# A change to a kernel

A Trainium2 kernel in Tile for eight cores. Each change is traced through the code before it is run; then its result is given, and at the end why.

## The inputs

From the reference program:

~~~python
D_MODEL = 1024
BATCH = 1
SEQ = 512
DEPTH = 2
EPS = 1e-6
N_BRANCH = 3
BRANCH_W = 1024
W_A = BRANCH_W
LRU_BLOCKS = 4
LRU_BLOCK = W_A // LRU_BLOCKS
CONV_W = 4
LRU_C = 8.0
W_B = BRANCH_W
RWKV_HEAD = 64
RWKV_HEADS = W_B // RWKV_HEAD
DECAY_LORA = 64
ICLR_LORA = 64
RWKV_GN_EPS = 64e-5
W_C = BRANCH_W
RET_HEADS = 4
RET_HEAD = W_C // RET_HEADS
RET_CHUNK = 128
ROPE_BASE = 10000.0
RET_GN_EPS = 1e-5
B_COLS = 4 * W_B + DECAY_LORA + ICLR_LORA
C_COLS = 4 * W_C
OFF_GA = W_A
OFF_B = 2 * W_A
OFF_C = OFF_B + B_COLS
OFF_M = OFF_C + C_COLS
N_IN = OFF_M + N_BRANCH * D_MODEL
kernel_name = "hybrid_rglru_rwkv7_retention_gated_merge"
_drawn_inputs = setup_float32
def setup_float32(seed: int = 0) -> dict:
    key = jax.random.key(0)
    ks = jax.random.split(key, 22)
    f32 = jnp.float32
    nrm = lambda k, shp: jax.random.normal(k, shp, f32)
    a_c = jax.random.uniform(ks[8], (DEPTH, W_A), f32, 0.9, 0.999)
    a_base = a_c ** (1.0 / LRU_C)
    return {
        "x": nrm(ks[0], (BATCH, SEQ, D_MODEL)),
        "norm_w": 1.0 + 0.02 * nrm(ks[1], (DEPTH, D_MODEL)),
        "w_in": nrm(ks[2], (DEPTH, D_MODEL, N_IN)) * D_MODEL ** -0.5,
        "b_merge": 0.02 * nrm(ks[3], (DEPTH, N_BRANCH * D_MODEL)),
        "conv_w": nrm(ks[4], (DEPTH, CONV_W, W_A)) * CONV_W ** -0.5,
        "conv_b": 0.02 * nrm(ks[5], (DEPTH, W_A)),
        "lru_gate_w": nrm(ks[6], (DEPTH, 2, LRU_BLOCKS, LRU_BLOCK, LRU_BLOCK)) * LRU_BLOCK ** -0.5,
        "lru_gate_b": 0.02 * nrm(ks[7], (DEPTH, 2, W_A)),
        "lru_lambda": jnp.log(a_base) - jnp.log1p(-a_base),
        "shift_mu": jax.random.uniform(ks[9], (DEPTH, B_COLS), f32),
        "decay_w0": jax.random.uniform(ks[10], (DEPTH, W_B), f32, -6.0, -1.0),
        "decay_w2": nrm(ks[11], (DEPTH, DECAY_LORA, W_B)) * 0.5 * DECAY_LORA ** -0.5,
        "iclr_a0": 0.1 * nrm(ks[12], (DEPTH, W_B)),
        "iclr_a2": nrm(ks[13], (DEPTH, ICLR_LORA, W_B)) * ICLR_LORA ** -0.5,
        "k_k": 0.85 + 0.05 * nrm(ks[14], (DEPTH, W_B)),
        "k_a": 1.0 + 0.05 * nrm(ks[15], (DEPTH, W_B)),
        "r_k": 0.1 * nrm(ks[16], (DEPTH, RWKV_HEADS, RWKV_HEAD)),
        "lnx_w": 1.0 + 0.02 * nrm(ks[17], (DEPTH, W_B)),
        "lnx_b": 0.02 * nrm(ks[18], (DEPTH, W_B)),
        "w_branch": nrm(ks[19], (DEPTH, N_BRANCH, BRANCH_W, D_MODEL)) * BRANCH_W ** -0.5,
        "w_out": nrm(ks[20], (DEPTH, D_MODEL, D_MODEL)) * D_MODEL ** -0.5,
        "final_norm_w": 1.0 + 0.02 * nrm(ks[21], (D_MODEL,)),
    }
def setup_float32(seed=0):
    import zlib
    import numpy as np
    out = dict(_drawn_inputs(seed))
    spreads = {}
    factors = {'b_merge': 8.0,
     'lru_gate_b': 41.992,
     'decay_w2': 6.686,
     'iclr_a0': 4.282,
     'k_k': 3.674,
     'k_a': 2.769,
     'lnx_w': 8.0,
     'lnx_b': 7.979,
     'final_norm_w': 7.553}
    for name, (base, spread) in spreads.items():
        noise = np.random.default_rng([zlib.crc32(name.encode()), seed]).standard_normal(out[name].shape)
        drawn = base * np.exp(spread * noise) if base else spread * noise
        out[name] = __import__('jax').numpy.asarray(drawn.astype(out[name].dtype))
    for name, factor in factors.items():
        out[name] = (out[name] * factor).astype(out[name].dtype)
    return out
def setup_inputs():
    return {k: jnp.asarray(v).astype(jnp.bfloat16) for k, v in setup_float32(0).items()}
~~~

## The kernel

This version passes the check below. Parts that the changes do not touch are left out, as marked.

~~~python
import math
import numpy as np
import ml_dtypes
import concourse.bass as bass
from concourse import mybir
BF = mybir.dt.bfloat16
F32 = mybir.dt.float32
I32 = mybir.dt.int32
A = mybir.ActivationFunctionType
O = mybir.AluOpType
ALL = ("core_a", "core_b", "hbm")
GROUPS = [list(range(8))]
D = 1024
L = 2
DB = {"hh", "S", "U0", "U1", "T0", "T1", "KR", "kh", "bb", "p_v", "p_r", "kp2", "EL", "em2", "PC", "p_k", "An", "tg", "thm0", "thm1", "thm2", "rkp", "sc", "kkn", "Vt", "tmB", "tmH", "W1", "W2", "G", "Nn", "QT", "yb"}
NSEG = 2
T = 512 // NSEG
RT = T // 8
NT = T // 128
NU = 2 * NT
OFF_GA = 1024
OFF_B = 2048
# ... lines 23 to 45 left out
def _consts():
# ... lines 47 to 53 left out
    def add(name, arr):
        nonlocal off
        cols[name] = (off, arr.shape[1])
        parts.append(arr.astype(np.float32))
        off += arr.shape[1]
    add("ident", np.eye(128))
    blk = (j // 64 == i // 64).astype(np.float32)
# ... lines 61 to 86 left out
class _Plan:
    def __init__(self):
        self.clk = dict(v=0.0, s=0.0, g=0.0, p=0.0, d=0.0)
# ... lines 90 to 97 left out
    def key(ap):
# ... lines 99 to 110 left out
    def run(self, op):
        t0 = self.start(op)
# ... lines 113 to 117 left out
        self.clk[op.eng] = t1
# ... lines 119 to 132 left out
    def engine(self, e, n):
        plan = self
        class E:
            def __getattr__(self, name):
                f = getattr(e, name)
                def call(*a, **k):
# ... lines 139 to 160 left out
                    return op if plan.defer else plan.run(op)
                return call
        return E()
def kernel(tc, ins, outs):
    nc = tc.nc
# ... lines 166 to 172 stand in the diff
    plan = _Plan()
    v, s, g, pe = (plan.engine(e, n_) for e, n_ in ((nc.vector, "v"), (nc.scalar, "s"), (nc.gpsimd, "g"), (nc.tensor, "p")))
    out = outs[0]
    from contextlib import ExitStack, contextmanager
    es = ExitStack()
    with es:
        wp = es.enter_context(tc.sbuf_pool(name="wp", bufs=1))
        kp = es.enter_context(tc.sbuf_pool(name="kp", bufs=1))
        sp = es.enter_context(tc.sbuf_pool(name="sp", bufs=2))
        gp = es.enter_context(tc.sbuf_pool(name="gp", bufs=2))
# ... lines 183 to 187 left out
        def ptile(tag, shape=None, dt=F32):
# ... lines 189 to 197 left out
        def big(shape=None, dt=F32, reads=1):
            return gtile("f", shape, dt, reads)
        def sm(shape=None, dt=F32, reads=1):
            return gtile("rw", shape, dt, reads)
        def rt(shape=None, dt=F32, reads=1):
            return gtile("f", shape, dt, reads)
        def ro(shape=None, dt=F32, reads=1):
            return gtile("f", shape, dt, reads)
        def wk(name, shape=None, dt=BF, bufs=None):
            kw = {"bufs": bufs if bufs is not None else (2 if name in DB or name[:2] in ("sa", "xa") else 1)}
            return sp.tile(shape or [128, T], dt, name=name, tag=name, **kw)
        def dma(o, i, eng=None):
            if eng is None:
                plan.clk["d"] = max(plan.clk["d"], 2.0) + (0.78 if o.shape[-1] >= 256 else 1.46) * int(np.prod(o.shape)) / 131072
                plan.ready[plan.key(o)] = plan.clk["d"] + 2
            return (eng or nc.sync).dma_start(out=o, in_=i)
# ... lines 214 to 220 stand in the diff
            return cst[:, o:o + n]
        pnw = kp.tile([24, 128], BF, name="pnw")
        dma(pnw[0:16, :], ins["norm_w"][:, :].rearrange("l (k p) -> (l k) p", p=128), nc.scalar)
        dma(pnw[16:24, :], ins["final_norm_w"][:].rearrange("(k p) -> k p", p=128), nc.scalar)
        prm = kp.tile([128, 128], BF, name="prm")
# ... lines 226 to 229 left out
        def addp(name, src, n=1, lay=True):
            nonlocal row
            if lay:
                for l in range(L):
                    pcol["%s%d" % (name, l)] = row + l * n
            else:
                pcol[name] = row
            tot = n * L if lay else n
# ... lines 238 to 244 stand in the diff
        pcol["mu0"], pcol["mu1"] = row, row + 4
        for l in range(L):
            pspec.append((row, 4, smu[l, 0:4096].rearrange("(j c) -> j c", j=4)[:, own]))
            row += 4
        addp("muL", smu[:, 4096:4224])
        addp("rk", ins["r_k"][:, :, :].rearrange("l h c -> l (h c)"))
        addp("lw", ins["lnx_w"][:, :])
        addp("lb", ins["lnx_b"][:, :])
# ... lines 253 to 261 stand in the diff
        W = []
        rmask = kp.tile([128, 512], BF, name="rmask")
        csq = kp.tile([128, 2, NSEG, 128], BF, name="csq")
        pend = []
        def hold(o, i_):
            pend.append((o, i_))
        def flush(n=None, dep=None):
            n = len(pend) if n is None else n
            for _ in range(min(n, len(pend))):
                o, i_ = pend.pop(0)
                if dep is not None:
                    plan.clk["d"] = max(plan.clk["d"], plan.clk["p"])
                d_ = dma(o, i_)
                if dep is not None:
                    tc.add_manual_dep(d_.ins, dep.ins.name, mybir.DependencyInfo(mybir.DependencyClass.Sync, mybir.DependencyReason.DATA), reason="pace loads")
# ... lines 277 to 292 stand in the diff
            d["w2a2"] = t
# ... lines 294 to 313 stand in the diff
            def ld2(name, width, src):
                t = wp.tile([128, 8, width], BF, name=name, tag=name)
                hold(t[:], src)
# ... lines 317 to 323 stand in the diff
            d["rq"] = ld2("rq", 256, wv[:, :, bass.ds(OFF_C + half * 256, 256)])
            d["rk"] = ld2("rk", 256, wv[:, :, bass.ds(OFF_C + 1024 + half * 256, 256)])
            d["rv"] = ld2("rv", 256, wv[:, :, bass.ds(OFF_C + 2048 + half * 256, 256)])
        def gates(l):
            d = W[l]
            wv = ins["w_in"][l].rearrange("(k p) n -> p k n", p=128)
# ... lines 330 to 334 left out
        def late(l):
            d = W[l]
            wv = ins["w_in"][l].rearrange("(k p) n -> p k n", p=128)
            t = wp.tile([128, 24, 128], BF, name="wb", tag="wb")
            for n in (2, 0, 1):
                hold(t[:, n * 8:n * 8 + 8, :], ins["w_branch"][l, n].rearrange("(k p) c -> p k c", p=128))
            d["wb"] = t
            t = wp.tile([128, 8, 1024], BF, name="wo", tag="wo")
            wov = ins["w_out"][l].rearrange("(k p) c -> p k c", p=128)
            for k in range(0, 8, 2):
# ... lines 345 to 350 stand in the diff
        late(0)
        flush(4)
        for i_, (r0, n, src) in enumerate(pspec):
            dma(prm[r0:r0 + n, :], src, (nc.gpsimd, nc.scalar)[i_ % 2])
        def bc(ap, shape):
            return ap.to_broadcast(shape)
        def rsqrt(x, n, op, c, name, out_dt=BF):
# ... lines 358 to 372 left out
        def allgather(dst, src, pat):
            cc, recv = opened[0], opened[1].pop(0)
            inc = cc.remote_dma_broadcast_einops(dst, src, remote_sem=recv, **pat)
            cc.wait_inc(recv, inc, acquire=[dst])
            plan.clk["g"] = max(plan.clk["g"], plan.at(src))
            d0 = max(plan.clk["d"], plan.at(src) + 0.5)
            plan.clk["d"] = d0 + 1.456 * plan.size(src) * (1 if "rearrange" in pat else 8) / 524288
            plan.put(dst, plan.clk["d"] + (1.0 if "rearrange" in pat else 0.6))
        opened = [None, []]
        def opencc(outs_):
            @contextmanager
            def f():
                with tc.collective(replica_groups=GROUPS, shared_outs=outs_, sems=len(outs_)) as cc:
                    opened[0], opened[1] = cc, list(cc.sems)
                    yield
            return f()
# ... lines 389 to 402 left out
        def new_h():
            return gp.tile([128, 8, 8, RT], BF, name="hT", tag="hT", bufs=3)
        lastw = [None]
        def new_wl():
            return gp.tile([128, 8, RT], F32, name="wlT", tag="wlT", bufs=3)
        def ensure(wt):
            while any(plan.key(o_) == plan.key(wt[:]) for o_, _ in pend):
                flush(1, pmm[0])
        def send_h(l, sg, hT, wlT):
            hm = gp.tile([128, 8, RT], BF, name="hm", tag="hm")
            yield from norm_rows(sg, 8 * l, hm[:])
            allgather(hT[:], hm[:], dict(repeat="R p k t -> S p k R t"))
            ensure(W[l]["wl"])
            pl = yield from ro([128, RT])
            for k in range(8):
                yield pe.matmul(pl[:], lhsT=W[l]["wl"][:, k, :], rhs=hm[:, k, :], start=(k == 0), stop=(k == 7))
            wlo = wk("wlo", [128, RT], F32, bufs=2)
            lastw[0] = yield s.copy(wlo[:], pl[:])
# ... lines 421 to 427 stand in the diff
            fl = flags[l, sg] = set()
            fp = flags.get((l, sg - 1))
            seq = l * NSEG + sg - 1
            fq = flags.get((seq // NSEG, seq % NSEG))
            def turn(name):
                while fq is not None and name not in fq:
                    yield None
            def after(*names):
# ... lines 436 to 442 stand in the diff
                early(1)
            cy = carry[l]
            first = sg == 0
            t0 = sg * T
            def proj(wt, lo=0, al=None, reads=1):
                ensure(wt)
                p = yield from (al or big)([128, T], reads=reads)
                for k in range(8):
                    mm = yield pe.matmul(p[:], lhsT=wt[:, k, lo:lo + 128], rhs=hT[:, k, :, :].rearrange("p r t -> p (r t)"), start=(k == 0), stop=(k == 7))
                return p
            def projq(wt, reads=2):
                ensure(wt)
                p = yield from big([128, 2, 128], reads=reads)
                for e in range(2):
                    for k in range(8):
                        rhs = hT[:, k, bass.ds(par * 4, 4), :].rearrange("p r t -> p (r t)")
                        yield pe.matmul(p[:, e, :], lhsT=wt[:, k, e * 128:e * 128 + 128], rhs=rhs, start=(k == 0), stop=(k == 7))
                return p
# ... lines 461 to 476 left out
            def spread(rn_, heads, al=sm):
                pb = yield from al([128, T])
                for tt in range(NT):
                    for h in range(heads):
                        n_ = 128 // heads
                        c_ = tt * heads + h
                        yield pe.matmul(pb[h * n_:h * n_ + n_, tt * 128:(tt + 1) * 128], lhsT=bc(rn_[:, c_:c_ + 1], [128, n_]), rhs=C("ident"), start=True, stop=True)
                return pb
            def got(nm):
                while nm not in bx:
                    yield None
# ... lines 488 to 502 stand in the diff
                z = yield from sm([128, T])
                yield pe.matmul(z[:], lhsT=w["w2a2"][0:64, :], rhs=tw[:], start=True, stop=True)
                za = yield from sm([128, T])
                yield pe.matmul(za[:], lhsT=w["w2a2"][64:128, :], rhs=wla[64:128, :], start=True, stop=True)
                thd = wk("thd", None, F32)
                yield s.activation(thd[:], z[:], A.Tanh, scale=0.5, bias=px("hw0", l))
                thA = wk("thA")
                yield s.activation(thA[:], za[:], A.Tanh, scale=0.5, bias=px("ha0", l))
                ldc = wk("ldc", None, F32)
                yield v.tensor_scalar(ldc[:], thd[:], -0.5 * DECAY_C, -0.5 * DECAY_C, O.mult, O.add)
                Lc = wk("Lc", None, F32)
                yield v.tensor_tensor_scan(Lc[:], C("rst"), ldc[:], 0.0, O.mult, O.add)
                EL = wk("EL", [128, NT, 130], BF)
                yield v.memset(EL[:, :, 1:2], 1.0)
                Lc3 = Lc[:].rearrange("p (n t) -> p n t", n=NT)
                yield s.activation(EL[:, :, 2:130], Lc3, A.Exp)
                em2 = wk("em2")
                yield s.activation(em2[:], Lc[:], A.Exp, scale=-1.0, bias=cbias[:, 0:1])
                PC = wk("PC", [128, NT], F32)
                yield s.activation(PC[:], Lc3[:, :, 127], A.Exp)
                bx["dec"] = EL, em2, PC, thA
            def th_x():
# ... lines 525 to 540 left out
                pv = yield from sm([128, NT, 128])
# ... lines 542 to 552 left out
            def th_b():
                kp2 = yield from got("kp2")
                rx = yield from got("rx")
                vx = yield from got("vx")
                rkp = wk("rkp")
                yield v.tensor_tensor(rkp[:], rx[:], kp2[:], O.mult)
                yield from turn("R")
                yield from inited()
                pbn = yield from sm([128, T])
                yield pe.matmul(pbn[:], lhsT=RKM[l][:], rhs=rkp[:], start=True, stop=True)
                bon = wk("bon")
                yield v.tensor_tensor(bon[:], pbn[:], vx[:], O.mult)
                tg = yield from got("tg")
                yield v.scalar_tensor_tensor(bon[:], bon[:], px("hlb", l), tg[:], O.add, O.mult)
                bx["btg"] = bon
            def th_r():
# ... lines 569 to 680 left out
                for tt in range(NT):
# ... lines 682 to 684 left out
                    S = cy.get("S")
# ... lines 686 to 714 left out
                rv = yield from rsqrt(pvs[:], NU, O.add, 64 * 64e-5, "yv")
                yield v.tensor_tensor(yw[:], yw[:], (yield from spread(rv, 2))[:], O.mult)
                btg = yield from got("btg")
                ysb = gp.tile([128, T], BF, name="ysb", tag="ysb")
                yield v.tensor_tensor(ysb[:], yw[:], btg[:], O.add)
                fl.add("R")
                yield from sends()
                allgather(YT["B"][:], ysb[:], dict(repeat="R p t -> S p R t"))
                fl.add("YB")
# ... lines 724 to 735 stand in the diff
                    while key not in w:
                        yield None
                    pg_ = yield from (projq if key == "rg" else proj)(w[key], reads=2)
                    pg_ = pg_[:].rearrange("p e t -> p (e t)") if key == "rg" else pg_[:]
                    tg = wk(nm)
                    yield s.activation(tg[:], pg_, A.Tanh, scale=0.5)
                    yield v.scalar_tensor_tensor(tg[:], tg[:], 1.0, pg_, O.add, O.mult)
# ... lines 743 to 748 stand in the diff
            def th_c():
                yield from turn("C")
                while "rq" not in w:
                    yield None
                def rot(xb, cs, sn, n, dst):
                    mc = wk("mcr", [128, 2, T])
                    ms = wk("msr", [128, 2, T])
                    cs = cs.unsqueeze(1).to_broadcast([128, 2, n])
                    sn = sn.unsqueeze(1).to_broadcast([128, 2, n])
                    yield v.tensor_tensor(mc[:, :, 0:n], xb[:, :, 0:n], cs, O.mult)
                    yield v.tensor_tensor(ms[:, :, 0:n], xb[:, :, 0:n], sn, O.mult)
                    yield v.tensor_tensor(dst[:, 0, :], mc[:, 0, 0:n], ms[:, 1, 0:n], O.subtract)
                    yield v.tensor_tensor(dst[:, 1, :], mc[:, 1, 0:n], ms[:, 0, 0:n], O.add)
                qT = wk("qT", [128, 2, 128])
# ... lines 763 to 803 stand in the diff
                yield s.copy(ob[:], po[:])
                pvs = yield from rt([128, 1])
                for e in range(2):
                    yield pe.matmul(pvs[:], lhsT=osq[:, e, :], rhs=C("ones")[:, 0:1], start=(e == 0), stop=(e == 1))
                rv = yield from rsqrt(pvs[:], 1, O.add, 256e-5, "ov")
                pb = yield from rt([128, 128])
                yield pe.matmul(pb[:], lhsT=bc(rv[:, 0:1], [128, 128]), rhs=C("ident"), start=True, stop=True)
                yield v.tensor_tensor(ob[:], ob[:], bc(pb[:].unsqueeze(1), [128, 2, 128]), O.mult)
                tg = yield from got("tgc")
                ysc = gp.tile([128, T], BF, name="ysc", tag="ysc")
                yield v.scalar_tensor_tensor(ysc[:], ob[:].rearrange("p e t -> p (e t)"), 8.0, tg[:], O.mult, O.mult)
                fl.add("C")
                yield from sends()
                allgather(YT["C"][:], ysc[:], dict(repeat="R p t -> S p R t"))
                fl.add("YC")
            def th_a():
                yield from turn("A")
# ... lines 821 to 851 stand in the diff
                av = wk("av", None, F32)
                yield s.activation(av[:], th[0][:], A.Exp, scale=px("c2", l), bias=px("c2", l))
                tu = wk("tu", None, F32)
                yield s.activation(tu[:], th[0][:], A.Tanh, scale=px("nc2", l), bias=px("nc2", l))
                m2 = wk("m2", None, F32)
                yield s.activation(m2[:], av[:], A.Square)
                yield v.scalar_tensor_tensor(m2[:], m2[:], 1.0, tu[:], O.add, O.mult)
                yield s.activation(m2[:], m2[:], A.Sqrt)
# ... lines 860 to 866 stand in the diff
                yield v.tensor_tensor_scan(hh[:], av[:], bi[:], 0.0 if first else cy["hh"][:, T - 1:T], O.mult, O.add)
                cy["hh"] = hh
                fl.add("hh")
                tg = yield from got("tga")
                ysa = gp.tile([128, T], BF, name="ysa", tag="ysa")
                yield v.tensor_tensor(ysa[:], hh[:], tg[:], O.mult)
                fl.add("A")
# ... lines 874 to 876 left out
            def th_m():
                yield from turn("M")
                yield from inited()
                while "pm" not in w:
                    yield None
                thm = bx["thm"] = []
                for n in range(3):
                    p = yield from proj(w["pm"][n])
                    t_ = wk("thm%d" % n)
                    yield s.activation(t_[:], p[:], A.Tanh, scale=0.5, bias=px("hbm", l, n))
                    thm.append(t_)
                if l == 0 and sg == NSEG - 1:
# ... lines 889 to 895 stand in the diff
                mg = []
                todo = [2, 0, 1]
                while todo:
                    here = [n_ for n_ in todo if "Y" + "ABC"[n_] in fl]
                    if not here or "M" not in fl:
# ... lines 901 to 904 left out
                    Y = YT["ABC"[n]]
# ... lines 906 to 917 left out
                MT = YT["MT"]
# ... lines 919 to 925 left out
                if l + 1 < L:
                    WL[l + 1, sg] = YT["wl"]
                    yield from send_h(l + 1, sg, YT["next"], YT["wl"])
                    H[l + 1, sg] = YT["next"]
                    if sg == NSEG - 1:
                        late(1)
                else:
                    FO = YT["next"]
                    yield from finish(sg, FO)
# ... lines 935 to 941 stand in the diff
            po = yield from ro([128, 2, 128], BF)
            for k in range(8):
                q = 32 * (k // 2)
                yield pe.transpose(po[q:q + 32, k % 2, :], fm[:, k, :], C("ident"))
            fo = kp.tile([128, 256], BF, name="xr_fo", tag="xr")
            yield v.tensor_copy(fo[:], po[:].rearrange("p k c -> p (k c)"))
            allgather(FO[:], fo[:], dict(repeat="R p f -> S p R f"))
        hs_ = [new_h() for sg in range(NSEG)]
# ... lines 950 to 975 left out
        def now(gen_):
            r_ = None
            while True:
# ... lines 979 to 982 left out
        xw0, xw1 = wk("rtmp", [128, 8, RT], F32), wk("mcr", [128, 8, RT], F32)
        for sg, xw in enumerate((xw0, xw1)):
            v.tensor_tensor(xw[:], xT[:, :, sg * RT:(sg + 1) * RT], bc(PN[:, 0:8].unsqueeze(2), [128, 8, RT]), O.mult)
# ... lines 986 to 992 stand in the diff
                hm = gp.tile([128, 8, RT], BF, name="hm", tag="hm")
                v.tensor_tensor(hm[:], xw[:], bc(rs0[:, cs_].unsqueeze(1), [128, 8, RT]), O.mult)
                allgather(hs_[sg][:], hm[:], dict(repeat="R p k t -> S p k R t"))
                hms.append(hm)
                H[0, sg] = hs_[sg]
            heat(*[512] * 7)
            for sg in range(NSEG):
# ... lines 1000 to 1004 left out
                wli = s.copy(wlo[:], pl[:])
                allgather(wls_[sg][:], wlo[:], dict(repeat="R p t -> S p R t"))
                WL[0, sg] = wls_[sg]
        heat(512)
        pt = ptile("f", [128, 128], BF)
        pe.transpose(pt[:], prm[:], C("ident"))
        P = kp.tile([128, 128], F32, name="P")
        v.tensor_copy(P[:], pt[:])
        heat(*[512] * 6)
        plan.clk.update(v=11.0, s=11.0, g=11.0, p=11.0, d=11.6)
# ... lines 1015 to 1021 stand in the diff
            return P[:, c:c + 1]
        xcol = {"omu": 0, "omuL": 4, "hw0": 5, "ha0": 6, "ka2": 7, "hlw": 8, "hlb": 9, "c2": 10, "nc2": 11, "hgb": 12, "hbm": 14, "t0": 17, "t1": 18}
        def px(name, l, j=0, n=1):
            c = xcol[name] + j
            return PX[:, l, c:c + n]
        cl = pcol["lam0"]
        assert pcol["lam1"] == cl + 1
# ... lines 1029 to 1035 stand in the diff
            yield v.tensor_scalar(px("omuL", l), pc("muL", l), -1.0, 1.0, O.mult, O.add)
            yield v.tensor_scalar(px("omu", l, 0, 4), P[:, c0:c0 + 4], -1.0, 1.0, O.mult, O.add)
            yield v.tensor_scalar(px("hw0", l), pc("w0", l), 0.5, None, O.mult)
            yield v.tensor_scalar(px("ha0", l), pc("a0", l), 0.5, None, O.mult)
            yield v.tensor_scalar(px("ka2", l), pc("ka", l), -1.0, 2.0, O.mult, O.add)
        def th_i():
            for l in range(L):
                yield v.tensor_scalar(RKM[l][:], C("blk"), pc("rk", l), 0.25, O.mult, O.mult)
# ... lines 1044 to 1053 left out
            for l in range(L):
                cb = pcol["gb%d" % l]
                yield v.tensor_scalar(px("hgb", l, 0, 2), P[:, cb:cb + 2], 0.5, None, O.mult)
                cb = pcol["bm%d" % l]
# ... lines 1058 to 1063 left out
            ini.add("i")
        ini = set()
        def inited():
            while not ini:
# ... lines 1068 to 1074 stand in the diff
        for m in range(1, 7):
            Xz[m] = kp.tile([128, NU, 128], BF, name="xz%d" % m)
            g.memset(Xz[m][:], 0.0)
        cbias = kp.tile([128, 2], F32, name="cbias")
# ... lines 1079 to 1081 left out
        def warm(op):
# ... lines 1083 to 1087 left out
            fill = cst[:, 0:n_]
            if len(op.out.shape) == 3:
                fill = fill.rearrange("p (b c) -> p b c", c=op.out.shape[2])
            k_ = plan.key(op.out)
            t0 = max(plan.clk["p"], plan.used.get(k_, 0.0))
# ... lines 1093 to 1104 stand in the diff
                moved = False
                for i, key in enumerate(order):
                    if key in started or key not in H:
                        continue
                    if i >= 2 and any(k_[0] == order[i - 2] for k_ in live):
                        continue
# ... lines 1111 to 1116 stand in the diff
                    for n_ in "CAB":
                        YT[n_] = gp.tile([128, 8, T], BF, name="Y" + n_, tag="Y" + n_, bufs=1)
                    YT["MT"] = gp.tile([128, 8, RT], BF, name="MT", tag="MT")
# ... lines 1120 to 1131 stand in the diff
                        rec[1] = rec[0].send(rec[2])
                        rec[2] = None
                        moved = moved or rec[1] is not None
                    except StopIteration:
                        moved = True
                        del live[key, nm]
                        if nm == "t":
# ... lines 1139 to 1142 left out
                for (key, nm), rec in live.items():
                    if rec[1] is not None:
                        t_ = plan.start(rec[1])
                        rank = (t_ + (0.0 if nm == "t" else 0.0 if nm in "rdpxb" else 0.1) + 0.2 * order.index(key), order.index(key), prio[nm])
                        if best is None or rank < best[0]:
                            best = (rank, rec)
                if best is None:
                    assert moved, (list(live), plan.free)
                    continue
                rec = best[1]
                warm(rec[1])
# ... lines 1154 to 1160 stand in the diff
~~~

## The check

Each version is built for the chip and then run in the instruction-level simulator with its race detector on. The run must end, and the outputs must be finite and agree with the reference within bounds. A version can fail by a data race, a semaphore race, a deadlock, NaN or inf, wrong values, a read of memory that it has not written, or a refusal by the build. The simulator fills memory that was never written with NaN and refuses most reads of bytes that still belong to an earlier tile. Tile gives a tile its slot at its first write; tiles of one tag take their slots in the order in which the code first writes them, while other ready work may be reordered; a deadlock over slots is found when the kernel is built. The race detector takes semaphore waits and drains, with what follows from them, as order. Queue order serves between TensorE's matmuls and transposes, except in the row-tile case below; on another engine it does not order a compute instruction's write after an earlier compute instruction's read, whatever the distance. It also counts as data races, when nothing orders them, two engines on one PSUM bank and 32-partition quadrant, reads included; two matmuls from different row tiles of one tiling mode into one bank and quadrant; and two Pool instructions in which different Q7 cores both read or both write the same 16 partitions, the cores being counted from each operand's start partition. A wait on an engine's compute instruction covers its earlier compute instructions. Most reads of SBUF or PSUM bytes last written under another tensor's name are refused, padding included.

## Change 1, to the kernel above

~~~diff
--- before.py
+++ after.py
@@ -166,7 +166,6 @@
     pid = nc.partition_id()
     par = pid % 2
     half = pid // 2
-    mate = half * 2 + (pid + 1) % 2
     cst_np, ccol, ret_np = _consts()
     cst_d = nc.inline_tensor(cst_np, name="cst")
     ret_d = nc.inline_tensor(ret_np, name="retm")
@@ -214,7 +213,7 @@
         xr = kp.tile([RT * NSEG, D], BF, name="xr", tag="xr")
         for sg in range(NSEG):
             dma(xr[sg * RT:(sg + 1) * RT, :], ins["x"][0, bass.ds(pid * RT + sg * T, RT), :])
-        cst = kp.tile([128, cst_np.shape[1]], BF, name="cst")
+        cst = kp.tile([128, ccol["cos"][0]], BF, name="cst")
         nc.scalar.dma_start(out=cst[:, 0:514], in_=cst_d[:, 0:514])
         def C(name):
             o, n = ccol[name]
@@ -238,7 +237,6 @@
             pspec.append((row, tot, src))
             row += tot
         own = bass.ds(pid * 128, 128)
-        oth = bass.ds(mate * 128, 128)
         for nm, key in (("w0", "decay_w0"), ("a0", "iclr_a0"), ("kk", "k_k"), ("ka", "k_a")):
             addp(nm, ins[key][:, :])
         smu = ins["shift_mu"][:, :]
@@ -253,9 +251,7 @@
         addp("lam", ins["lru_lambda"][:, :])
         addp("gb", ins["lru_gate_b"][:, :, :].rearrange("l g c -> (l g) c"), 2)
         addp("cwo", ins["conv_w"][:, :, own].rearrange("l j c -> (l j) c"), 4)
-        addp("cwm", ins["conv_w"][:, :, oth].rearrange("l j c -> (l j) c"), 4)
         addp("cbo", ins["conv_b"][:, own])
-        addp("cbm", ins["conv_b"][:, oth])
         bmv = ins["b_merge"][:, :].rearrange("l (n c) -> (l n) c", n=3)
         addp("bm", bmv[:, own], 3)
         assert row <= 128, row
@@ -277,16 +273,20 @@
         def early(l):
             d = {}
             wv = ins["w_in"][l].rearrange("(k p) n -> p k n", p=128)
-            def ld(name, width, src, l=l):
-                t = wp.tile([128, 8, width], BF, name="%s%d" % (name, l))
+            t = wp.tile([128, 8, 128], BF, name="wl%d" % l, tag="wl")
+            hold(t[:], wv[:, :, OFF_B + 4096:OFF_B + 4224])
+            d["wl"] = t
+            W.append(d)
+        def early2(l):
+            d = W[l]
+            wv = ins["w_in"][l].rearrange("(k p) n -> p k n", p=128)
+            def ld(name, src, l=l):
+                t = wp.tile([128, 8, 128], BF, name="%s%d" % (name, l), tag=name)
                 hold(t[:], src)
                 return t
-            d["wl"] = ld("wl", 128, wv[:, :, OFF_B + 4096:OFF_B + 4224])
-            for jn, nm in enumerate(["r", "k", "v", "g"]):
-                pass
-            d["k"] = ld("wk", 128, wv[:, :, bass.ds(OFF_B + 1024 + pid * 128, 128)])
-            d["r"] = ld("wr", 128, wv[:, :, bass.ds(OFF_B + pid * 128, 128)])
-            d["v"] = ld("wv", 128, wv[:, :, bass.ds(OFF_B + 2048 + pid * 128, 128)])
+            d["k"] = ld("wk", wv[:, :, bass.ds(OFF_B + 1024 + pid * 128, 128)])
+            d["r"] = ld("wr", wv[:, :, bass.ds(OFF_B + pid * 128, 128)])
+            d["v"] = ld("wv", wv[:, :, bass.ds(OFF_B + 2048 + pid * 128, 128)])
             t = wp.tile([128, 128], BF, name="w2a2%d" % l)
             hold(t[0:64, :], ins["decay_w2"][l])
             hold(t[64:128, :], ins["iclr_a2"][l])
@@ -294,20 +294,18 @@
             o_ = ccol["cos"][0]
             if l == 0:
                 hold(cst[:, 514:o_], cst_d[:, 514:o_])
-            d["g"] = ld("wg", 128, wv[:, :, bass.ds(OFF_B + 3072 + pid * 128, 128)])
+            d["g"] = ld("wg", wv[:, :, bass.ds(OFF_B + 3072 + pid * 128, 128)])
             if l == 0:
-                hold(cst[:, o_:], cst_d[:, o_:])
-                hold(rmask[:], ret_d[bass.ds(half, 1), :, bass.ds(par * 128, 512)].rearrange("o p n -> p (o n)"))
                 for i_, nm in enumerate(("cos", "sin")):
                     o_ = ccol[nm][0]
                     for sg in range(NSEG):
                         hold(csq[:, i_, sg, :], cst_d[:, bass.ds(par * 128 + o_ + sg * T, 128)])
+                hold(rmask[:], ret_d[bass.ds(half, 1), :, bass.ds(par * 128, 512)].rearrange("o p n -> p (o n)"))
             t = wp.tile([128, 2, 2, 128], BF, name="gw%d" % l)
             gsrc = ins["lru_gate_w"][l, :, 0]
-            hold(t[:, 0], gsrc[:, bass.ds(par * 128, 128), :].rearrange("g p c -> p g c"))
-            hold(t[:, 1], gsrc[:, bass.ds(128 - par * 128, 128), :].rearrange("g p c -> p g c"))
+            for e in range(2):
+                hold(t[:, e], gsrc[:, e * 128:e * 128 + 128, :].rearrange("g p c -> p g c"))
             d["gw"] = t
-            W.append(d)
         def mid(l, part):
             d = W[l]
             wv = ins["w_in"][l].rearrange("(k p) n -> p k n", p=128)
@@ -317,7 +315,6 @@
                 return t
             if part:
                 d["ga"] = ld2("ga", 128, wv[:, :, bass.ds(OFF_GA + pid * 128, 128)])
-                d["xm"] = ld2("xm", 128, wv[:, :, bass.ds(mate * 128, 128)])
                 d["xo"] = ld2("xo", 128, wv[:, :, bass.ds(pid * 128, 128)])
                 d["rg"] = ld2("rg", 256, wv[:, :, bass.ds(OFF_C + 3072 + half * 256, 256)])
                 return
@@ -345,6 +342,7 @@
                 hold(t[:, k:k + 2, :], wov[:, k:k + 2, :])
             d["wo"] = t
         early(0)
+        early2(0)
         mid(0, 0)
         mid(0, 1)
         gates(0)
@@ -421,7 +419,8 @@
             allgather(wlT[:], wlo[:], dict(repeat="R p t -> S p R t"))
         carry = [dict() for _ in range(L)]
         pmm = [None]
-        flags, H, WL, owner, YT = {}, {}, {}, [None], {}
+        flags, H, WL, owner, YT = {}, {}, {}, [-1], {}
+        order = [(l, sg) for l in range(L) for sg in range(NSEG)]
         def stage(l, sg):
             hT = H[l, sg]
             bx = {}
@@ -436,7 +435,7 @@
                 while fp is not None and not set(names) <= fp:
                     yield None
             def sends():
-                while owner[0] != (l, sg):
+                while owner[0] != order.index((l, sg)):
                     yield None
             w = W[l]
             if l == 0 and sg == NSEG - 1:
@@ -488,15 +487,20 @@
                 return bx[nm]
             def th_p():
                 yield from turn("p")
+                while "r" not in w or "v" not in w:
+                    yield None
                 bx["kx"] = yield from psh("k", "k", 1)
                 bx["rx"] = yield from psh("r", "r", 0)
                 bx["vx"] = yield from psh("v", "v", 2)
                 fl.add("p")
+                reload2()
             def th_d():
                 yield from turn("front")
                 while l and not ini:
                     yield None
                 wla = yield from shift("wl", WL[l, sg][:].rearrange("p r t -> p (r t)"), pc("muL", l), px("omuL", l))
+                while "w2a2" not in w:
+                    yield None
                 tw = wk("tw", [64, T])
                 yield s.activation(tw[:], wla[0:64, :], A.Tanh)
                 ensure(w["w2a2"])
@@ -724,12 +728,32 @@
             def th_g():
                 yield from turn("g")
                 yield from after("g")
+                while "g" not in w:
+                    yield None
                 gx = yield from psh("g", "g", 3)
                 tg = wk("tg")
                 yield s.activation(tg[:], gx[:], A.Tanh, scale=0.5)
                 yield v.scalar_tensor_tensor(tg[:], tg[:], 1.0, gx[:], O.add, O.mult)
                 bx["tg"] = tg
                 fl.add("g")
+                reload2()
+            def exch():
+                if "ex" not in bx:
+                    bx["ex"] = gp.tile([128, 768], BF, name="ex", tag="ex")
+                return bx["ex"]
+            def th_e():
+                while "ekv" not in bx or "ecv" not in bx or owner[0] != order.index((l, sg)) - 1:
+                    yield None
+                EX = YT["EX"]
+                allgather(EX[:], bx["ex"][:], dict(repeat="R p f -> S p R f"))
+                fl.add("E")
+                cvp = wk("cvp", [128, 2, T])
+                yield v.tensor_copy(cvp[:], EX[:, bass.ds(half * 2, 2), 512:768])
+                bx["cv"] = cvp
+                kv = wk("kv%d" % sg, [128, NT, 512])
+                yield s.copy(kv[:], EX[:, bass.ds(half * 2, 2), 0:512])
+                cy["kv%d" % sg] = kv
+                bx["kv"] = kv
             def th_h():
                 for key, nm, fw in (("rg", "tgc", "C"), ("ga", "tga", "A")):
                     yield from turn(fw)
@@ -743,6 +767,9 @@
                     bx[nm] = tg
                 fl.add("h")
                 reload()
+            def reload2():
+                if l == 0 and sg == NSEG - 1 and {"p", "g"} <= fl:
+                    early2(1)
             def reload():
                 if l == 0 and sg == NSEG - 1 and {"h", "conv"} <= fl:
                     mid(1, 1)
@@ -763,41 +790,36 @@
                 xb = wk("xrot", [128, 2, T])
                 yield s.copy(xb[:, :, 0:128], (yield from projq(w["rq"], 1))[:])
                 yield from rot(xb, csq[:, 0, sg, :], csq[:, 1, sg, :], 128, qT)
-                kT = wk("kTr%d" % sg, [128, 2, T])
+                ex = exch()
                 xb = wk("xrot", [128, 2, T])
-                for e in range(2):
-                    yield s.copy(xb[:, e, :], (yield from proj(w["rk"], 128 * e))[:])
-                yield from rot(xb, C("cos")[:, t0:t0 + T], C("sin")[:, t0:t0 + T], T, kT)
-                rvt = wk("rvt%d" % sg, [128, NT, 256])
-                for tt in range(NT):
-                    ensure(w["rv"])
-                    pv = yield from big([128, 256])
-                    for k in range(8):
-                        nr = 128 // RT
-                        yield pe.matmul(pv[:], lhsT=hT[:, k, tt * nr:(tt + 1) * nr, :].rearrange("p r t -> p (r t)"), rhs=w["rv"][:, k, :], start=(k == 0), stop=(k == 7))
-                    mean = wk("rmean", [128, 1], F32)
-                    vf = wk("rvf", [128, 256])
-                    yield s.activation(vf[:], pv[:], A.Copy, accum_out=mean[:])
-                    yield v.tensor_scalar(mean[:], mean[:], 1.0 / 256, None, O.mult)
-                    yield v.tensor_scalar(rvt[:, tt, :], vf[:], mean[:], None, O.subtract)
-                cy["kT%d" % sg], cy["rvt%d" % sg] = kT, rvt
+                yield s.copy(xb[:, :, 0:128], (yield from projq(w["rk"], 1))[:])
+                yield from rot(xb, csq[:, 0, sg, :], csq[:, 1, sg, :], 128, ex[:, 0:256].rearrange("p (e t) -> p e t", e=2))
+                ensure(w["rv"])
+                pv = yield from big([128, 256])
+                for k in range(8):
+                    yield pe.matmul(pv[:], lhsT=hT[:, k, bass.ds(par * 4, 4), :].rearrange("p r t -> p (r t)"), rhs=w["rv"][:, k, :], start=(k == 0), stop=(k == 7))
+                mean = wk("rmean", [128, 1], F32)
+                vf = wk("rvf", [128, 256])
+                yield s.activation(vf[:], pv[:], A.Copy, accum_out=mean[:])
+                yield v.tensor_scalar(mean[:], mean[:], 1.0 / 256, None, O.mult)
+                yield v.tensor_scalar(ex[:, 256:512], vf[:], mean[:], None, O.subtract)
+                bx["ekv"] = True
                 if l == 0 and sg == NSEG - 1:
                     mid(1, 0)
-                yield from after("kv")
-                fl.add("kv")
+                yield from got("kv")
                 njt = (t0 + T) // 128
                 pS = yield from rt([128, njt, 128])
                 for jj in range(njt):
                     jt = njt - 1 - jj
                     for e in range(2):
-                        yield pe.matmul(pS[:, jj, :], lhsT=cy["kT%d" % (jt // NT)][:, e, (jt % NT) * 128:(jt % NT) * 128 + 128], rhs=qT[:, e, :], start=(e == 0), stop=(e == 1))
+                        yield pe.matmul(pS[:, jj, :], lhsT=cy["kv%d" % (jt // NT)][:, jt % NT, e * 128:e * 128 + 128], rhs=qT[:, e, :], start=(e == 0), stop=(e == 1))
                 st = wk("st", [128, 512])
                 yield v.tensor_tensor(st[:, 0:njt * 128], pS[:].rearrange("p j t -> p (j t)"), rmask[:, 0:njt * 128], O.mult)
                 po = yield from rt([128, 2, 128], reads=2)
                 for e in range(2):
                     for jj in range(njt):
                         jt = njt - 1 - jj
-                        yield pe.matmul(po[:, e, :], lhsT=cy["rvt%d" % (jt // NT)][:, jt % NT, 128 * e:128 * e + 128], rhs=st[:, jj * 128:jj * 128 + 128], start=(jj == 0), stop=(jj == njt - 1))
+                        yield pe.matmul(po[:, e, :], lhsT=cy["kv%d" % (jt // NT)][:, jt % NT, 256 + 128 * e:384 + 128 * e], rhs=st[:, jj * 128:jj * 128 + 128], start=(jj == 0), stop=(jj == njt - 1))
                 osq = wk("osq", [128, 2, 128])
                 yield s.activation(osq[:], po[:], A.Square)
                 ob = wk("ob", [128, 2, 128])
@@ -821,31 +843,30 @@
                 yield from inited()
                 while "rg" not in w:
                     yield None
-                cv = []
-                for key, cw, cb in (("xo", "cwo", "cbo"), ("xm", "cwm", "cbm")):
-                    yield from after("cv" + key)
-                    xa = wk("xa" + key, [128, T + 4])
-                    if first:
-                        yield v.memset(xa[:, 0:4], 0.0)
-                    else:
-                        yield s.copy(xa[:, 0:4], cy["xa" + key][:, T:T + 4])
-                    yield s.copy(xa[:, 4:T + 4], (yield from proj(w[key]))[:])
-                    cy["xa" + key] = xa
-                    fl.add("cv" + key)
-                    pcv = yield from rt([128, T])
-                    for jx in range(4):
-                        yield pe.matmul(pcv[:], lhsT=DG[l, cw][:, jx, :], rhs=xa[:, 1 + jx:T + 1 + jx], start=(jx == 0), stop=(jx == 3))
-                    o = wk("conv" + key)
-                    yield s.activation(o[:], pcv[:], A.Identity, bias=pc(cb, l))
-                    cv.append(o)
+                yield from after("cv")
+                xa = wk("xa", [128, T + 4])
+                if first:
+                    yield v.memset(xa[:, 0:4], 0.0)
+                else:
+                    yield s.copy(xa[:, 0:4], cy["xa"][:, T:T + 4])
+                yield s.copy(xa[:, 4:T + 4], (yield from proj(w["xo"]))[:])
+                cy["xa"] = xa
+                fl.add("cv")
+                pcv = yield from rt([128, T])
+                for jx in range(4):
+                    yield pe.matmul(pcv[:], lhsT=DG[l, "cwo"][:, jx, :], rhs=xa[:, 1 + jx:T + 1 + jx], start=(jx == 0), stop=(jx == 3))
+                own_ = exch()[:, 512:768]
+                yield s.activation(own_, pcv[:], A.Identity, bias=pc("cbo", l))
+                bx["ecv"] = True
                 fl.add("conv")
                 reload()
+                cv = yield from got("cv")
                 th = []
                 for gi in range(2):
                     ensure(w["gw"])
                     p = yield from rt([128, T])
                     for e in range(2):
-                        yield pe.matmul(p[:], lhsT=w["gw"][:, e, gi, :], rhs=cv[e][:], start=(e == 0), stop=(e == 1))
+                        yield pe.matmul(p[:], lhsT=w["gw"][:, e, gi, :], rhs=cv[:, e, :], start=(e == 0), stop=(e == 1))
                     t_ = wk("th%d" % gi, None, F32)
                     yield s.activation(t_[:], p[:], A.Tanh, scale=0.5, bias=px("hgb", l, gi))
                     th.append(t_)
@@ -860,7 +881,7 @@
                 if first:
                     yield v.memset(m2[:, 0:1], 1.0)
                 bi = th[1]
-                yield v.scalar_tensor_tensor(bi[:], th[1][:], 1.0, cv[0][:], O.add, O.mult)
+                yield v.scalar_tensor_tensor(bi[:], th[1][:], 1.0, own_, O.add, O.mult)
                 yield v.scalar_tensor_tensor(bi[:], bi[:], 0.25, m2[:], O.mult, O.mult)
                 yield from after("hh")
                 hh = wk("hh", None, F32)
@@ -889,7 +910,7 @@
                     gates(1)
                 fl.add("M")
             def th_t():
-                while owner[0] != (l, sg):
+                while owner[0] != order.index((l, sg)):
                     yield None
                 ensure(w["wb"])
                 ensure(w["wo"])
@@ -935,7 +956,9 @@
                     for q in range(4):
                         dst = out[0, sg * T:(sg + 1) * T, q * 256:q * 256 + 256].rearrange("(R r) c -> r R c", r=RT)
                         dma(dst, FO[32 * q:32 * q + 32, :, :], nc.sync)
-            return dict(t=th_t(), r=th_r(), p=th_p(), d=th_d(), x=th_x(), b=th_b(), c=th_c(), a=th_a(), g=th_g(), m=th_m(), h=th_h())
+                while (l, sg) != order[-1] and "E" not in flags.get(order[order.index((l, sg)) + 1], ()):
+                    yield None
+            return dict(t=th_t(), e=th_e(), r=th_r(), p=th_p(), d=th_d(), x=th_x(), b=th_b(), c=th_c(), a=th_a(), g=th_g(), m=th_m(), h=th_h())
         def finish(sg, FO):
             fm = wk("fm", [128, 8, RT])
             yield from norm_rows(sg, 16, fm[:])
@@ -986,7 +1009,10 @@
         rs0 = now(rsqrt(pp0[:], NR, O.add, D * 1e-6, "rz", F32))
         wls_ = [new_wl() for sg in range(NSEG)]
         hms = []
-        with opencc([h_[:] for h_ in hs_] + [w_[:] for w_ in wls_]):
+        YT["EX"] = gp.tile([128, 8, 768], BF, name="EX", tag="EX", bufs=1)
+        blk = opencc([h_[:] for h_ in hs_] + [w_[:] for w_ in wls_] + [YT["EX"][:]])
+        blk.__enter__()
+        if True:
             for sg in range(NSEG):
                 cs_ = slice(sg * RT, (sg + 1) * RT)
                 xw = (xw0, xw1)[sg]
@@ -1015,7 +1041,7 @@
         for sg in range(NSEG):
             plan.put(hs_[sg][:], 12.4 + 1.5 * sg)
             plan.put(wls_[sg][:], 13.4 + 0.4 * sg)
-        flush(None, wli)
+        flush(5, wli)
         PX = kp.tile([128, L, 24], F32, name="PX")
         def pc(name, l, j=0):
             c = pcol["%s%d" % (name, l)] + j
@@ -1029,7 +1055,7 @@
         RKM, DG = [], {}
         for l in range(L):
             RKM.append(kp.tile([128, 128], BF, name="rkm%d" % l))
-            for cw in ("cwo", "cwm"):
+            for cw in ("cwo",):
                 DG[l, cw] = kp.tile([128, 4, 128], BF, name="dg%s%d" % (cw, l))
         def front_params(l):
             c0 = pcol["mu%d" % l]
@@ -1068,7 +1094,7 @@
                 yield None
         now(front_params(0))
         for l in range(L):
-            for cw in ("cwo", "cwm"):
+            for cw in ("cwo",):
                 for jx in range(4):
                     g.tensor_scalar(DG[l, cw][:, jx, :], C("ident"), pc(cw, l, jx), None, O.mult)
         Xz = {}
@@ -1093,12 +1119,10 @@
             n = int(WARM * (plan.start(op) - t0) / max(0.032, 0.00083 * n_))
             for _ in range(n):
                 nc.tensor.matmul(op.out, lhsT=C("ident")[:, 0:m_], rhs=fill, start=True, stop=True)
-        order = [(l, sg) for l in range(L) for sg in range(NSEG)]
-        prio = {k_: i for i, k_ in enumerate("trdpxbgcamhi")}
+        prio = {k_: i for i, k_ in enumerate("terdpxbgcamhi")}
         live = {(order[0], "i"): [th_i(), None, None]}
         started = set()
         nstage = 0
-        blk = None
         plan.defer = True
         if True:
             while True:
@@ -1111,6 +1135,9 @@
                     started.add(key)
                     for nm, gen_ in stage(*key).items():
                         live[key, nm] = [gen_, None, None]
+                if owner[0] == -1 and "E" in flags.get(order[0], ()):
+                    blk.__exit__(None, None, None)
+                    owner[0] = None
                 if owner[0] is None and nstage < len(order) and order[nstage] in started:
                     l, sg = order[nstage]
                     YT.clear()
@@ -1120,12 +1147,14 @@
                     YT["next"] = new_h() if l + 1 < L else gp.tile([128, 8, 256], BF, name="FO", tag="hT", bufs=3)
                     if l + 1 < L:
                         YT["wl"] = new_wl()
+                    if nstage + 1 < len(order):
+                        YT["EX"] = gp.tile([128, 8, 768], BF, name="EX", tag="EX", bufs=1)
                     blk = opencc([x_[:] for x_ in YT.values()])
                     blk.__enter__()
-                    owner[0] = (l, sg)
+                    owner[0] = nstage
                 if not live:
                     break
-                for (key, nm), rec in sorted(live.items(), key=lambda it: (it[0][1] != "t", order.index(it[0][0]), prio[it[0][1]])):
+                for (key, nm), rec in sorted(live.items(), key=lambda it: (it[0][1] not in "te", order.index(it[0][0]), prio[it[0][1]])):
                     if rec[1] is not None:
                         continue
                     try:
@@ -1154,7 +1183,7 @@
                 rec[2] = plan.run(rec[1])
                 if rec[1].eng == "p":
                     pmm[0] = rec[2]
-                    if pend and plan.clk["d"] < plan.clk["p"] + 0.3:
+                    while pend and plan.clk["d"] < plan.clk["p"] + (0.3 if nstage else 3.0):
                         flush(1, pmm[0])
                 rec[1] = None
             print("PLANEND", plan.clk)
~~~

### Trace

1. The hunks, in order.
 - `mate` and `oth` go, with parameter rows `cwm` and `cbm`. Tile `cst` shrinks to `ccol["cos"][0]` columns.
 - `early` keeps only `wl` (tag `wl`). `early2` loads k, r, v, g under one-slot tags, and also `w2a2`, the rest of `cst`, `csq`, `rmask` and `gw` in natural row order. `xm` goes.
 - `order` moves up and `owner` becomes an index starting at -1. Waits are added for `r`/`v`, `w2a2` and `g`, and `reload2` is new.
 - `exch` (tag `ex`, 2 slots), `th_e` with `EX` (1 slot), `cvp`, `kv0` and `kv1` are new.
 - `th_c` computes K and V for one 128-token chunk; `th_a` convolves only its own channels.
 - `th_t` ends by waiting for the next stage's `E`.
 - The first collective block stays open and has a fifth output. `flush(None)` becomes `flush(5)`, the pacing `if` becomes a `while`, and `DG` keeps only `cwo`.

2. Shortened `cst`. Who still reads cos or sin from it? `rot` for keys used `C("cos")`; it now uses `csq[:, 0, sg, :]`. `csq` is filled from `cst_d`, the DRAM copy, which keeps all columns. What follows sin in the table is left out. The warm-up's `cst[:, 0:n_]` stays within the first 514 columns.

3. Parameter rows. Listed rows fall by 8+2 to 56, starting row aside. The transpose reads all of `prm`, but rows past the end existed before as well; how they are filled is left out and the fill is not touched. `pcol` follows `row`, and `DG` asks only for `cwo`.

4. `flush(5, wli)`: can something unflushed be read? The queue runs wl, wk, wr, wv (taken by `flush(4)`), then decay_w2, iclr_a2, cst[514:], wg, csq(0,0) (taken by `flush(5)`), then three csq, rmask, two gw, rq and on. `csq` and `rmask` have no `ensure`. Their first reader, `th_c`, begins with `projq(w["rq"], 1)`; its `ensure` pops in order until rq has left, so csq and rmask are written earlier in program order. `gw`, `wb` and `wo` carry printed `ensure` calls, and `proj` covers the rest of its operands. The `cst` tail went out with the five.

5. One-slot weights. Does wk1 overwrite wk0 while it is needed? `early2(1)` runs when `{"p", "g"} <= fl` in stage (0,1). Stage (0,0) is past both through `turn`. Each of the two callers adds its own flag first, so only the later call passes, once. All layer-0 readers are then emitted and the DMA waits on the slot. `wl0` is read only in the preamble. `W[1]` is appended by `early(1)` at stage (0,1)'s creation, before `send_h(1, ...)` or `stage(1, 0)` needs it.

6. Layer-1 keys. `th_p` waits for `r` and `v`, with `k` assigned before them; `th_d` waits for `w2a2`; `th_g` for `g`. `th_a` uses `w["gw"]` without a key wait. It first needs `cv` of (1,0), thus owner 1 and `A` and `C` of (0,1); stage (0,1)'s p and g projections lead its recurrence, so the load should have been queued well before. Not proven, but unlikely to bite.

7. Receive semaphores. First block: hs0, hs1, wl0, wl1, EX are five outputs, with five allgathers. Blocks 0 and 1: C, A, B, MT, next, wl, EX are seven against C, A, B, MT, h, wl, EX. Block 2: C, A, B, MT, FO, EX, six. Block 3: five, no EX. `pop(0)` never runs dry, and every core runs the same order.

8. Does the wait for `E` form a cycle? `th_e` of stage n+1 needs owner n. (0,0)'s E needs owner -1, and its inputs `ekv` and `ecv` need no send. (0,1) starts at once. (1,0) starts when (0,0) has left `live`, which takes E of (0,1), sent under owner 0. (0,1)'s `th_t` then waits on E of (1,0), whose `H` was set in block 0. (1,1) starts once (0,1) is gone and its E goes under owner 2. The chain advances.

9. `EX` has one slot, yet `fl.add("E")` precedes the copies. The block may be closed and the next `EX` listed in `opencc` before `v.tensor_copy(cvp[:], EX[...` and `s.copy(kv[:], ...` are emitted. Is the old data lost? The local name `EX` still holds the old tile. Tile's release depends on every accessor of a tile, the two later copies included, so the new tile gets the slot only after them. Could that wait be circular? The copies need the old receive, already emitted, plus slots of `cvp` and `kv`. The previous `cvp` readers precede flag `A`, passed by `turn("A")` before `ecv`. The previous `kv` readers precede flag `C`. Nothing in the newly opened block is needed, and the copies sit on Vector and Scalar queues. How the block's entry is scheduled is not printed; on the shown lines there is no cycle.

10. Values. Chunk `par` is `bass.ds(par * 4, 4)` times 32 tokens, 128 in all. Core 2·half+tt therefore supplies chunk tt, and `EX[:, bass.ds(half * 2, 2), 0:512]` gives `[128, 2, 512]`, the shape of `kv`. Columns 0:256 are K as (e, t), read at `e * 128`. Columns 256:512 are V with tokens on partitions, read at `256 + 128 * e`. For (0,1), jt=3 reads kv1 slot 1 and jt=0 reads kv0 slot 0. `cvp[:, e, :]` is core 2·half+e, matching `gw` rows `e * 128`. The mean is still over the head's 256 columns.

11. Unwritten bytes? `ex` gets 0:256 from `rot`, 256:512 from the subtraction and 512:768 from the convolution; `ekv` and `ecv` are set after those are emitted. `own_` is read later in `bi` from the same tile; its two slots cover the next stage. In `th_c`, `xrot` is written and read only in 0:128. `xa` still gets two slots through `name[:2]`.

12. Engines and space. The EX copies are SBUF to SBUF on Vector and Scalar, with index at most 6+2=8. The V product accumulates [128,256] fp32, 1 KiB, within the bank of 2 KiB that the Trainium skill gives as a matmul's limit. EX adds 12 KiB, ex 3, cvp 1. Shared weights save 10 KiB, xm 2, cst about 2, dg 2, xa and conv about 2. The total does not grow.

13. Emission loop. The pacing `while` ends because each flush raises `clk["d"]`. `assert moved` could trip if `ekv` or `ecv` were set with no other operation pending, since `th_e` is polled first; other threads normally hold work.

14. Weighing. No certain fault appears. The riskiest access is the late read of the old `EX`, closed by Tile's release counting all accessors and by the local `EX = YT["EX"]`. The forecast is a pass; a slot deadlock around `EX` is the main alternative.

Verdict before the run: it passes the check (chance of passing: 70 in 100).

### Result

The version deadlocked.

~~~text
concourse.bass_interp.DeadlockException: Deadlock detected!
Tile EX_850 (needed by I-851, InstRemoteDMABroadcastHostgenTriggerAnt from kernel.py::383) is waiting for a slot of tag 'EX' (without tag= or offset=, a tile's tag is its name) of pool 'gp' (bufs=1); all of that tag's slots are held by EX_221.
If the tiles on a line above must be live at the same time, raise bufs= for their tag or give some of them another tag.
Core 0, ins I-852, InstRegisterAlu from kernel.py::383 deadlocked waiting for instruction I-851, InstRemoteDMABroadcastHostgenTriggerAnt from kernel.py::383 to start in instruction I-852
Core 0, ins I-920, InstTensorTensor from kernel.py::116 deadlocked waiting for instruction I-852, InstRegisterAlu from kernel.py::383 to start in instruction I-920
Core 0, ins I-941, InstMatmult from kernel.py::116 deadlocked waiting for instruction I-920, InstTensorTensor from kernel.py::116 to complete in instruction I-941
Core 0, ins I-942, InstMatmult from kernel.py::1121 deadlocked waiting for instruction I-941, InstMatmult from kernel.py::116 to start in instruction I-942
Core 0, ins I-943, InstMatmult from kernel.py::1121 deadlocked waiting for instruction I-942, InstMatmult from kernel.py::1121 to start in instruction I-943
Core 0, ins I-943, InstMatmult from kernel.py::1121 deadlocked waiting for instruction I-941, InstMatmult from kernel.py::116 to start in instruction I-943
Core 0, ins I-944, InstMatmult from kernel.py::116 deadlocked waiting for instruction I-943, InstMatmult from kernel.py::1121 to start in instruction I-944
Core 0, ins I-944, InstMatmult from kernel.py::116 deadlocked waiting for instruction I-941, InstMatmult from kernel.py::116 to start in instruction I-944
Core 0, ins I-945, InstMatmult from kernel.py::116 deadlocked waiting for instruction I-944, InstMatm
~~~

## Trying a fix

I-851, from the `with tc.collective(...)` line, is a trigger at a block's entry. It needs EX_850's slot, which EX_221 holds until its readers `v.tensor_copy(cvp[:], ...)` and `s.copy(kv[:], ...)` have run. The change's `fl.add("E")` stands before both, so the loop closes the first block and enters the next before it emits them. I-852 waits behind I-851, I-920 behind I-852 (likely on Pool), and matmul I-941 needs I-920's result. The message is cut at I-945; likely earlier Vector or Scalar work needs those matmuls and holds the copies. Step 9 saw this order but missed the queues. One repair is to emit both copies before the next entry. Moving the flag does so for the first exit and for `th_t`'s wait in every later block; a second `EX` slot would cost 12 KiB.

~~~diff
--- before.py
+++ after.py
@@ -747,5 +747,4 @@
                 EX = YT["EX"]
                 allgather(EX[:], bx["ex"][:], dict(repeat="R p f -> S p R f"))
-                fl.add("E")
                 cvp = wk("cvp", [128, 2, T])
                 yield v.tensor_copy(cvp[:], EX[:, bass.ds(half * 2, 2), 512:768])
@@ -755,4 +754,5 @@
                 cy["kv%d" % sg] = kv
                 bx["kv"] = kv
+                fl.add("E")
             def th_h():
                 for key, nm, fw in (("rg", "tgc", "C"), ("ga", "tga", "A")):
~~~

Every reader of an `EX` tile now precedes the entry that lists the next one, so the slot wait points only backwards. The copies need slots of `cvp`, `kv0` and `kv1`, whose earlier readers precede flags `A` and `C`, already passed before `ecv` and `ekv`. No tile or semaphore count grows. The remaining risk is a fault hidden by the early deadlock, such as a race around the longer first block. A pass is more likely than not. Chance of passing: 71 in 100.

The patched version passed the check.

The pass, in the simulator and not on a chip, bears out the order of `fl.add("E")` and the two copies. It does not identify the work ahead of the copies, which stays a guess. "before it emits them" is certain only for the `kv` copy: the loop picks one operation after `th_e` has set the flag and yielded the `cvp` copy, so that copy may go out before the block is closed. The patch cures the fault and keeps the whole change, giving up only an earlier opening of the next block. "missed the queues" is inexact: step 9 named them but not the work ahead.

## Why change 1 failed

When a tile's last reader is written after something that stalls on the slot's next tile, that stall can hold up the very reader that frees the slot. The message's slot line and the order of first writes given under the check support this rule. Before the change no `EX` existed, and the first collective block ended with its `with`, before the main loop opened another.

On a chip. The build stops while the instructions are being ordered, so no program exists and nothing reaches a chip.

The trace in hindsight. Step 9 went wrong. It found the exact spot, "`EX` has one slot, yet `fl.add("E")` precedes the copies", and closed it with "Tile's release depends on every accessor of a tile". That protects the old bytes; it does not show that the release can be reached. The step checked the old receive, the slots of `cvp` and `kv`, and the queues on which the copies sit, but not what could stand ahead of the copies in those queues. It even noted that the scheduling of the block's entry is not printed, and still found no cycle.

Step 8 followed `E` as progress between stages and never asked what it promised about the buffer. Step 14 named a slot deadlock around `EX` as the alternative, yet gave 70 for a pass. Apart from the failure, step 3 miscounts: with the starting row aside, the listed parameter rows fall by 10 from 56 to 46, not to 56.

To carry over. When a flag lets a later block take the slot of an older tile, check that every reader of the old tile is emitted before the flag is set, or that nothing a later reader needs or queues behind waits for the new tile; a release that counts all readers can itself be part of the deadlock.
